# A change to a kernel

A Trainium2 kernel in raw Bass. Each change is traced through the code before it is run; then its result is given, and at the end why.

## The inputs

From the reference program:

~~~python
D_MODEL = 1024
BATCH = 1
SEQ = 256
DEPTH = 2
GRID_W = 64
CTX_LEN = 256
ROPE_THETA = 10000.0
NORM_EPS = 1e-6
SUBLN_EPS = 1e-5
LN_EPS = 1e-5
Q_BLOCK = 128
A_GROUPS = 8
A_WIDTH = D_MODEL // 2
A_GROUP_DIM = A_WIDTH // A_GROUPS
A_CHUNK = 128
B_HEADS = 4
B_HEAD_DIM = 64
B_V_DIM = 2 * B_HEAD_DIM
B_WIDTH = B_HEADS * B_V_DIM
B_QK = B_HEADS * 2 * B_HEAD_DIM
EVEN_IN = 3 * A_WIDTH + 2 * B_QK + 2 * B_WIDTH
EVEN_MIX = A_WIDTH + B_WIDTH
EVEN_SPLITS = (A_WIDTH, 2 * A_WIDTH, 3 * A_WIDTH, 3 * A_WIDTH + B_QK,
               3 * A_WIDTH + 2 * B_QK, 3 * A_WIDTH + 2 * B_QK + B_WIDTH)
C_HEADS = 8
C_NOPE = 128
C_ROPE = 64
C_V = 128
C_Q_RANK = 256
C_KV_RANK = 128
C_WIDTH = C_HEADS * C_V
ODD_IN = C_Q_RANK + C_KV_RANK + C_ROPE + C_WIDTH
ODD_SPLITS = (C_Q_RANK, C_Q_RANK + C_KV_RANK, C_Q_RANK + C_KV_RANK + C_ROPE)
N_EVEN = (DEPTH + 1) // 2
N_ODD = DEPTH // 2
F32 = jnp.float32
GLA_HEADS = 4
GLA_VW = D_MODEL // 2
GLA_DV = GLA_VW // GLA_HEADS
GLA_LORA = 16
def setup_inputs(seed=0):
    out = dict(first_inputs(seed))
    for name, value in second_inputs(seed + 1).items():
        if name != "x":
            out[name + "_2"] = value
    return out
def setup_inputs(seed=0):
    import zlib
    import numpy as np
    out = dict(_drawn_inputs(seed))
    spreads = {}
    factors = {'norm_w': 4.775,
     'ada_b': 3.534,
     'a_bs': 7.172,
     'a_ln_w': 7.886,
     'a_ln_b': 8.0,
     'b_lq1': 4.838,
     'b_lk1': 2.781,
     'b_lq2': 200.0,
     'b_lk2': 4.395,
     'b_subln_w': 6.906,
     'c_q_norm_w': 8.0,
     'c_kv_norm_w': 8.0,
     'gla_a_b_2': 4.827,
     'gla_norm_g_2': 4.761,
     'rwkv_w2_2': 8.0,
     'rwkv_a0_2': 3.099,
     'rwkv_k_k_2': 3.323,
     'rwkv_lnx_g_2': 2.803,
     'rwkv_lnx_b_2': 4.949}
    for name, (base, spread) in spreads.items():
        noise = np.random.default_rng([zlib.crc32(name.encode()), seed]).standard_normal(out[name].shape)
        drawn = base * np.exp(spread * noise) if base else spread * noise
        out[name] = __import__('jax').numpy.asarray(drawn.astype(out[name].dtype))
    for name, factor in factors.items():
        out[name] = (out[name] * factor).astype(out[name].dtype)
    return out
~~~

## The kernel

This version passes the check below. Parts that the changes do not touch are left out, as marked.

~~~python
import math
from contextlib import ExitStack, contextmanager
import numpy as np
import concourse.bass as bass
from concourse import mybir
F32 = mybir.dt.float32
F32R = mybir.dt.float32r
BF16 = mybir.dt.bfloat16
U32 = mybir.dt.uint32
ALU = mybir.AluOpType
ACT = mybir.ActivationFunctionType
AX_X = mybir.AxisListType.X
P = 128
D = 1024
KC = D // P
T = 256
TC = 512
SLOT = 2048
SLOTS = 4
WB = SLOT // KC
PARTS = 4
PART = SLOT // PARTS
BANK = 512
BANKS = 8
A_W, A_G = 512, 8
B_H, B_D, B_V = 4, 64, 128
C_H, C_N, C_R, C_V, C_Q, C_KV = 8, 128, 64, 128, 256, 128
G_H, G_K, G_V, G_LORA, G_TAU = 4, 64, 128, 16, 16.0
# ... lines 29 to 49 left out
def constants():
    i = np.arange(P)
    tiles = lambda a: np.concatenate([a[:P], a[P:]], -1)
    parts = {
        "ident": np.eye(P),
        "ones": np.ones((P, P)),
        "headones": (i[:, None] // 64 == i[None, :] // 64) * 1.0,
# ... lines 57 to 62 stand in the diff
    parts["axcos"], parts["axsin"] = tiles(ca), tiles(sa)
    c, s = rope_tables(S_D)
    parts["cosA"], parts["sinA"] = tiles(c), tiles(s)
    c, s = rope_tables(I_D)
    parts["cosI"], parts["sinI"] = tiles(c), tiles(s)
    q = np.arange(T)
# ... lines 69 to 71 left out
    at, off = {}, 0
    for name, a in parts.items():
        at[name] = (off, a.shape[1])
        off += a.shape[1]
    return np.concatenate(list(parts.values()), 1).astype(np.float32), at
def masks():
# ... lines 78 to 87 left out
    at, off = {}, 0
    for name, x in parts.items():
        at[name] = (off, x.shape[1])
        off += x.shape[1]
    return np.concatenate(list(parts.values()), 1).astype(np.uint32), at
CONST, CONST_AT = constants()
# ... lines 94 to 104 left out
ROW_AT, _o = {}, 0
for _n, _w in ROWS:
    ROW_AT[_n] = (_o, _w)
    _o += _w
NROWS = _o
class Steps:
    def __init__(self, sem):
        self.sem, self.n = sem, 0
    def step(self, ins):
        ins.then_inc(self.sem, 1)
        self.n += 1
        return self.n
    def settle(self, eng, n=None):
        eng.wait_ge(self.sem, self.n if n is None else n)
def spread(ap, axis, n):
    a = ap.unsqueeze(axis)
    shape = list(a.shape)
    shape[axis] = n
    return a.broadcast_to(shape)
class Core:
    def __init__(self, nc, ctx, dram):
# ... lines 126 to 128 left out
        self.ident = self.sb("ident", [P, P])
        self.cols = self.sb("cols", [P, COLS2])
        self.ring = [self.sb(f"ring{s}", [P, SLOT]) for s in range(SLOTS)]
        self.bank = [ctx.enter_context(nc.psum_tensor(f"bank{b}", [P, BANK], F32)) for b in range(BANKS)]
        self.landed = [self.sem(f"weights_landed{s}") for s in range(SLOTS)]
        self.filled = self.sem("bank_filled")
        self.drained = {"act": self.sem("act_drained"), "dve": self.sem("dve_drained")}
# ... lines 136 to 138 left out
        self.hi_ready, self.lo_ready, self.consumed = self.sem("w_hi_ready"), self.sem("w_lo_ready"), self.sem("w_consumed")
        self.nparts = 0
        self.split_ahead = 0
        self.ndrained = {"act": 0, "dve": 0}
# ... lines 143 to 148 left out
        self.free_at = []
        self.fed = 0
        self.taken = 0
    def sb(self, name, shape, dt=F32):
        self.made[name] = self.made.get(name, 0) + 1
        if self.made[name] > 1:
            name = f"{name}_{self.made[name]}"
        return self.ctx.enter_context(self.nc.sbuf_tensor(name, shape, dt))
# ... lines 157 to 162 left out
    def sem(self, name):
        return self.whole.enter_context(self.nc.semaphore(name))
    def col(self, name, i=0, n=1):
        o = COL_AT[name][0] + i
        return self.cols[:, o:o + n] if o < COLS2 else self.cols1[:, o - COLS2:o - COLS2 + n]
    def feed(self, sync, count):
        end = min(len(self.plan), self.taken_before + count + SLOTS)
        while self.fed < end:
            b = self.fed
            if b >= SLOTS:
                sync.wait_ge(*self.free_at[b - SLOTS])
            src, n = self.plan[b]
            dst = self.ring[b % SLOTS][:, 0:n]
            if len(src.shape) == 3:
                dst = dst.rearrange("p (k n) -> p k n", k=src.shape[1])
            sync.dma_start(dst, src).then_inc(self.landed[b % SLOTS], 16)
            self.fed += 1
    def ask_root(self, dve, x, scale, eps, src=None):
        dve.tensor_scalar(x, x if src is None else src, scale, eps, ALU.mult, ALU.add).then_inc(self.radicand, 1)
# ... lines 182 to 191 left out
    def take(self, pe):
        b = self.taken
        pe.wait_ge(self.landed[b % SLOTS], 16 * (b // SLOTS + 1))
# ... lines 195 to 198 left out
class Fills:
    def __init__(self, k, owners):
        self.k, self.owners = k, owners
        self.base = k.nfilled
        self.dbase = dict(k.ndrained)
        seen = dict(self.dbase)
        self.count = []
        for o in owners:
            seen[o] += 1
            self.count.append((o, seen[o]))
        k.ndrained.update(seen)
    def bank(self, n):
        return self.k.bank[n % BANKS]
    def wait_free(self, pe, n):
        if n >= BANKS:
            owner, count = self.count[n - BANKS]
            pe.wait_ge(self.k.drained[owner], count)
    def wait_drained(self, eng, n):
        owner, count = self.count[n]
        eng.wait_ge(self.k.drained[owner], count)
    def fill(self, ins):
        ins.then_inc(self.k.filled, 1)
        self.k.nfilled += 1
    def wait_full(self, eng, n):
        eng.wait_ge(self.k.filled, self.base + n + 1)
# ... lines 224 to 246 stand in the diff
        act.wait_ge(k.landed[b % SLOTS], 16 * (b // SLOTS + 1))
        if g >= PARTS:
            act.wait_ge(k.consumed, g - PARTS + 1)
        act.activation(k.hi[g % PARTS][:, 0:n], src, ACT.Copy).then_inc(k.hi_ready, 1)
    def low(self, eng, h):
        k, g = self.k, self.h0 + h
# ... lines 253 to 256 left out
        eng.tensor_tensor(k.lo[g % PARTS][:, 0:n], src, k.hi[g % PARTS][:, 0:n].bitcast(F32), ALU.subtract).then_inc(k.lo_ready, 1)
    def parts(self, pe, h):
        k, g, w = self.k, self.h0 + h, self.widths[h // PARTS]
        pe.wait_ge(k.hi_ready, g + 1)
        pe.wait_ge(k.lo_ready, g + 1)
# ... lines 262 to 265 left out
    def wait_done(self, eng, h):
        eng.wait_ge(self.k.consumed, self.h0 + h + 1)
class Ahead:
    def __init__(self, k):
        self.split = Split(k, [k.plan[k.taken][1] // KC], ahead=True)
        k.split_ahead = PARTS
    def high(self, act):
        for h in range(PARTS):
            self.split.high(act, h)
# ... lines 275 to 287 stand in the diff
                seen[owner(b, i)] += 1
            counts.append(dict(seen))
        k.ndrained.update(seen)
        if beside:
            beside.begin(counts, loaded, 16 * len(loads))
        @block.tensor
        def _(pe):
            if norm:
                norm.tensor(pe)
            for b in range(n):
# ... lines 298 to 303 stand in the diff
                    w = split.parts(pe, PARTS * b + part)
                    if norm and b == 0:
                        norm.wait_chunk(pe, KC // PARTS * (part + 1) - 1)
                    for i, (kind, arg) in enumerate(outs(b)):
                        bank = k.bank[4 * (b % 2) + i]
                        groups = [(0, widths[b])] if kind == "token" else arg
# ... lines 310 to 322 left out
        def program(name, eng):
# ... lines 324 to 326 left out
            for b in range(-1, n):
                for h in range(PARTS * (b + 1), PARTS * (b + 2)):
                    if h < PARTS * n and act:
                        split.high(eng, h)
                    if h < PARTS * n and low:
                        split.low(eng, h)
                if norm and b == -1 and name != "pool":
                    (norm.scalar if act else norm.vector)(eng)
                if b >= 0 and name != "pool":
                    for i in range(len(outs(b))):
# ... lines 337 to 342 stand in the diff
        def _(act):
            program("act", act)
        @block.vector
# ... lines 346 to 348 left out
        def _(pool):
            program("pool", pool)
        @block.sync
# ... lines 352 to 358 stand in the diff
    if kind == "act":
        return eng.activation(dst, src, func)
    return eng.tensor_copy(dst, src)
def plan_columns(k, w, c0, c1):
    for c in range(c0, c1, WB):
        n = min(WB, c1 - c)
        k.plan.append((w.rearrange("(k p) n -> p k n", p=P)[:, :, c:c + n], KC * n))
def setup(k):
# ... lines 367 to 371 left out
    with nc.Block() as block:
# ... lines 373 to 379 left out
        def _(act):
            o = CONST_AT["ident"][0]
            act.dma_start(k.ident[:, :], d["const"][:, o:o + P]).then_inc(loaded, 16)
            o = CONST_AT["ones"][0]
            act.dma_start(k.ones[:, :], d["const"][:, o:o + P]).then_inc(loaded, 16)
# ... lines 385 to 411 stand in the diff
                pe.wait_ge(ready, 2)
                for b in range(n):
                    if 2 <= b < KC + 2:
                        rms.sum(pe, b - 2)
                    if b >= MOD_BANKS:
                        pe.wait_ge(k.drained["dve"], k.ndrained["dve"] + b - MOD_BANKS + 1)
                    for part in range(PARTS):
                        hi, lo = split.parts(pe, PARTS * b + part)
                        for c in range(KC // PARTS):
                            cc = KC // PARTS * part + c
                            pe.matmul(k.bank[b % MOD_BANKS][0:4, 0:WB], parts[:, cc, :], hi[:, c, :], start=(cc == 0), stop=False,
                                      skip_group_check=True)
# ... lines 424 to 438 stand in the diff
                    if b < n:
                        for part in range(PARTS):
# ... lines 441 to 465 stand in the diff
        self.squared, self.summed, self.scaled, self.rounded, self.ready = (
            k.sem(f"{s}_{layer}") for s in ("squared", "summed", "scaled", "rounded", "normed"))
        self.rstd = rstd[:, 0:tokens]
    def square(self, act, c):
        act.activation(self.work[:, c, 0:self.tokens], self.k.h[:, c, 0:self.tokens], ACT.Square).then_inc(self.squared, 1)
    def sum(self, pe, c):
        pe.wait_ge(self.squared, c + 1)
        mm = pe.matmul(self.k.bank[7][:, 0:self.tokens], self.k.ones[:, :], self.work[:, c, 0:self.tokens], start=(c == 0), stop=(c == KC - 1))
        if c == KC - 1:
            mm.then_inc(self.summed, 1)
    def stats(self, dve):
        k = self.k
        dve.wait_ge(self.summed, 1)
        k.ask_root(dve, self.rstd, 1.0 / D, 1e-6, k.bank[7][:, 0:self.tokens])
# ... lines 480 to 486 stand in the diff
            k.root(act, self.rstd)
        done = []
        for c in range(KC + 1):
            if c < KC:
                act.wait_ge(self.scaled, c + 1)
                x = self.work[:, c, 0:self.tokens]
                if self.layer is None:
                    k.act.step(act.activation(x, x, ACT.Copy, scale=k.col("final_w", c)))
                else:
                    for s in range(self.tokens // T):
                        o = self.work[:, c, s * T:s * T + T]
                        k.act.step(act.activation(o, o, ACT.Identity, bias=k.mod[:, self.layer, c, s:s + 1],
                                                  scale=k.mod[:, self.layer, 8 + c, s:s + 1]))
                done.append(k.act.n)
            if c >= 1:
                k.act.settle(act, done[c - 1])
                act.activation(self.out[0][:, c - 1, 0:self.tokens], self.work[:, c - 1, 0:self.tokens], ACT.Copy).then_inc(self.rounded, 1)
    def vector(self, dve):
        k, n = self.k, self.tokens
# ... lines 506 to 511 stand in the diff
            if c >= 2:
                dve.wait_ge(self.rounded, c - 1)
                dve.tensor_tensor(lo[:, c - 2, 0:n], self.work[:, c - 2, 0:n], hi[:, c - 2, 0:n].bitcast(F32), ALU.subtract).then_inc(self.ready, 1)
    def wait_chunk(self, pe, c):
        pe.wait_ge(self.ready, c + 1)
def alone(k, norm):
    with k.nc.Block() as block:
        k.begin()
        ahead = Ahead(k)
# ... lines 521 to 537 left out
class EarlySquares:
    def __init__(self, k, rms, name):
        self.k, self.rms = k, rms
        n = rms.tokens
        self.sq, self.acc = k.sb(f"sq_{name}", [P, 2, n]), k.sb(f"sq_acc_{name}", [P, n])
        self.squared, self.added = k.sem(f"chunks_squared_{name}"), k.sem(f"squares_added_{name}")
    def begin(self, counts, loaded, n_loaded):
        self.steps = self.k.dve.n
        self.drained = [c["dve"] for c in counts]
    def tensor(self, pe, b):
        if b < KC // 2:
            return
        k, bank = self.k, self.k.bank[7][:, 0:self.rms.tokens]
        pe.wait_ge(self.added, KC - 3)
        pe.matmul(bank, k.ones[:, :], self.acc[:, :], start=True, stop=False)
        for j in range(2):
            pe.wait_ge(self.squared, KC - 1 + j)
            mm = pe.matmul(bank, k.ones[:, :], self.sq[:, j, :], start=False, stop=j == 1)
        mm.then_inc(self.rms.summed, 1)
    def scalar(self, act, b):
        k, n = self.k, self.rms.tokens
        act.wait_ge(k.dve.sem, self.steps + n // T * (b + 1))
        act.wait_ge(k.drained["dve"], self.drained[b])
        if b:
            act.wait_ge(self.added, 2 * b - 1)
        for j in range(2):
            act.activation(self.sq[:, j, :], k.h[:, 2 * b + j, 0:n], ACT.Square).then_inc(self.squared, 1)
    def vector(self, dve, b):
        if b == KC // 2 - 1:
            return
        dve.wait_ge(self.squared, 2 * b + 2)
        if b == 0:
            dve.tensor_tensor(self.acc[:, :], self.sq[:, 0, :], self.sq[:, 1, :], ALU.add).then_inc(self.added, 1)
        else:
            for j in range(2):
                dve.wait_ge(self.added, 2 * b - 1 + j)
                dve.tensor_tensor(self.acc[:, :], self.acc[:, :], self.sq[:, j, :], ALU.add).then_inc(self.added, 1)
    def gpsimd(self, pool, b):
        pass
class Totals:
    def __init__(self, k, name):
        self.k = k
        self.acc = k.small_f32[:, KC * T:(KC + 2) * T].rearrange("p (c t) -> p c t", c=2)
        self.summed, self.added = k.sem(f"ln_totals_{name}"), k.sem(f"pairs_added_{name}")
    def begin(self, counts, loaded, n_loaded):
        self.counts = counts
    def tensor(self, pe, b):
        if b < KC // 2:
            return
        k = self.k
        pe.wait_ge(self.added, 2)
        for j in range(2):
            pe.matmul(k.bank[6][:, 0:T], k.ones[:, :], self.acc[:, j, :], start=j == 0, stop=False)
        pe.wait_ge(k.drained["dve"], self.counts[b - 1]["dve"])
        for j in range(2):
            mm = pe.matmul(k.bank[6][:, 0:T], k.ones[:, :], k.y[:, KC - 2 + j, :], start=False, stop=j == 1)
        mm.then_inc(self.summed, 1)
    def scalar(self, act, b):
        pass
    def vector(self, dve, b):
        k, y = self.k, self.k.y
        if b < KC // 2 - 1:
            at = slice(2 * b + 2, 2 * b + 4)
            k.dve.step(dve.tensor_tensor(y[:, at, :], k.xh[:, at, :].bitcast(F32), k.xl[:, at, :].bitcast(F32), ALU.add))
        if b in (1, 2):
            dve.wait_ge(k.drained["dve"], self.counts[b]["dve"])
            if b == 2:
                dve.wait_ge(self.added, 1)
            dve.tensor_tensor(self.acc, y[:, 0:2, :] if b == 1 else self.acc, y[:, 2 * b:2 * b + 2, :], ALU.add).then_inc(self.added, 1)
    def gpsimd(self, pool, b):
        pass
def project_out(k, src, tokens, update, name, beside):
    per = 2 if tokens == T else 1
    outs = [("feature", [(0, P), (P, 2 * P)])] if per == 2 else [("feature", [(0, P)]), ("feature", [(P, 2 * P)])]
    project(k, src, tokens, [WB] * (D // WB), lambda b: outs,
            lambda kind, eng, b, i, bank: update(eng, 2 * b + i, bank), lambda b, i: "dve", beside=beside)
def to_feature_major(k, jobs, name, project_next=False):
# ... lines 615 to 617 left out
    with nc.Block() as block:
        k.begin()
        ahead = Ahead(k) if project_next else None
# ... lines 621 to 659 left out
def rope_axial(eng, k, x, cos, sin, heads, tmp, S=None):
    S = S or k.pool
# ... lines 662 to 666 left out
    for s in range(2):
        for e in range(2):
            S.step(eng.tensor_tensor(t4[:, :, s, e, :], x4[:, :, s, 1 - e, :], spread(s4[:, s, e, :], 1, heads), ALU.mult))
    S.settle(eng)
    x3, t3 = x.rearrange("p (h d) -> p h d", h=heads), tmp.rearrange("p (h d) -> p h d", h=heads)
# ... lines 672 to 684 stand in the diff
        self.rms = rms
        self.k, self.proj, self.wsT, self.row, self.const, self.mix, self.lam = k, proj, wsT, row, const, mix, lam
        self.tmp = mix[:, 0, A_W:2 * A_W]
        self.vn = mix[:, 1:3, A_W:2 * A_W]
        self.lprod = mix[:, 3, A_W:A_W + 2 * B_D]
        self.stats = k.sb("stats", [P, 4, 6])
        self.mean = k.sb("mean", [P, 4, 2])
        self.rstd = k.sb("rstd", [P, 4])
        self.lsum = k.sb("lsum", [P, 2])
        self.normed, self.mixed, self.gated, self.lams = (k.sem(n) for n in ("v_normed", "v_mixed", "gated", "lambda_sums"))
    def begin(self, counts, loaded, n_loaded):
        self.counts, self.loaded, self.n_loaded = counts, loaded, n_loaded
# ... lines 697 to 710 left out
    def scalar(self, act, b):
        if b == 4:
            act.wait_ge(self.lams, 1)
            act.activation(self.lsum[:, :], self.lsum[:, :], ACT.Exp).then_inc(self.lams, 1)
            self.k.root(act, self.rstd[:, :])
    def gpsimd(self, pool, b):
        if b < 10:
            return
        k = self.k
        m, c0 = (b - 10) // 2, (3 * A_W, 4 * A_W)[b % 2]
        pool.wait_ge(self.loaded, self.n_loaded)
        pool.wait_ge(k.drained["dve"], self.counts[9]["dve"])
        cos, sin = self.const("axcos")[:, m * B_D:m * B_D + B_D], self.const("axsin")[:, m * B_D:m * B_D + B_D]
        rope_axial(pool, k, self.proj[:, m, c0:c0 + 512], cos, sin, 2 * B_H, self.tmp)
        k.pool.settle(pool)
    def norm(self, dve, m):
        S, x = self.k.dve, self.vn[:, m % 2, :]
# ... lines 728 to 733 left out
        dve.tensor_tensor(x, x, self.row("a_ln_b"), ALU.add).then_inc(self.normed, 1)
    def gate(self, dve, m):
        S, out = self.k.dve, self.mix[:, m, 0:A_W]
# ... lines 737 to 748 left out
    def vector(self, dve, b):
        k, S = self.k, self.k.dve
        if b == 4:
            dve.wait_ge(self.loaded, self.n_loaded)
            dve.wait_ge(self.rms.ready, KC)
# ... lines 754 to 756 left out
            dve.wait_ge(k.drained["act"], self.counts[3]["act"])
# ... lines 758 to 769 left out
        if m == -1:
            self.norm(dve, 1)
            dve.wait_ge(k.drained["act"], self.counts[5]["act"])
# ... lines 773 to 781 left out
def diff_attention(k, proj, qT, kT, row, nlam, mix):
# ... lines 783 to 794 left out
    combined, turned, turned_out = k.sem("combined"), k.sem("turned"), k.sem("turned_out")
# ... lines 796 to 913 left out
def attention(k, units, n_keys, scores_of, value_of, scale, bias_of, store, name):
# ... lines 915 to 922 left out
    normed, turned, turned_out = k.sem(f"normed_{name}"), k.sem(f"turned_{name}"), k.sem(f"turned_out_{name}")
    mixed, stored = k.sem(f"attended_{name}"), k.sem(f"stored_{name}")
    bank = lambda u: k.bank[(0, 1, 6, 7)[u % 4]][:, 0:n_keys]
    with nc.Block() as block:
        k.begin()
        ahead = Ahead(k)
# ... lines 929 to 953 left out
        def _(act):
            ahead.high(act)
            for u in range(N + 2):
                if u < N:
# ... lines 958 to 961 left out
                    act.activation(prob[:, u % 3, :], src, ACT.Exp, bias=mx[:, u % 3:u % 3 + 1],
                                   scale=scale if bias_of is None else 1.0,
# ... lines 964 to 1006 left out
def odd_project(k, xn, cq, ckv, zT, norm):
    def outs(b):
# ... lines 1009 to 1011 left out
    def store(name, eng, b, i, bank):
# ... lines 1013 to 1149 left out
def first_block(k):
    nc, d = k.nc, k.d
    h = k.h
    def residual(layer):
        def update(dve, n, bank):
            for s in range(2):
                c, o, which = (n, h[:, n, s * T:s * T + T], s) if layer == 0 else (n + s, h[:, n + s, 0:T], 0)
                ins = dve.scalar_tensor_tensor(out=o, in0=bank[:, s * T:s * T + T], scalar=k.mod[:, layer, 16 + c, which:which + 1],
                                               in1=o, op0=ALU.mult, op1=ALU.add)
                if s == 0:
                    k.dve.step(ins)
# ... lines 1161 to 1176 stand in the diff
            modulation(k, rms)
            with k.room():
                proj = k.sb("proj", [P, 4, 7 * A_W])
# ... lines 1180 to 1186 stand in the diff
                for c0, dst in ((3 * A_W, qT), (4 * A_W, kT)):
                    for m in range(4):
                        jobs.append(([proj[:, m, c0 + P * f:c0 + P * f + P] for f in range(4)], dst[:, :, m * P:m * P + P]))
# ... lines 1190 to 1196 left out
            rms = RmsNorm(k, 1, TC, rstd, "sums")
            project_out(k, mixT, TC, residual(0), "even", EarlySquares(k, rms, "even"))
        with k.room():
# ... lines 1200 to 1202 left out
            with k.room():
                xn = k.sb("xn1_hi", [P, KC, TC], F32R), k.sb("xn1_lo", [P, KC, TC], F32R)
# ... lines 1205 to 1230 left out
            def store(dve, unit, bank):
# ... lines 1232 to 1243 left out
            rms = RmsNorm(k, None, T, rstd, "sums", (k.xh, k.xl))
# ... lines 1245 to 1249 left out
class LayerNorm:
    def __init__(self, k, g, b, name, work, totalled):
        self.k, self.g, self.b, self.totalled = k, g, b, totalled
        self.y = k.y
        self.work, self.mean, self.rstd = work[:, 0:KC, :], work[:, KC, :], work[:, KC + 1, :]
        if not k.norms:
            k.ln_sems = [k.sem(s) for s in ("ln_summed", "ln_centred", "ln_squared", "ln_scaled", "ln_rounded", "ln_ready")]
        self.summed, self.centred, self.squared, self.scaled, self.rounded, self.ready = k.ln_sems
        self.before, self.chunks = k.norms, KC * k.norms
        k.norms += 1
    def tensor(self, pe):
        k = self.k
        for c in range(KC):
            pe.wait_ge(self.squared, self.chunks + c + 1)
            mm = pe.matmul(k.bank[7][:, 0:T], k.ones[:, :], self.work[:, c, :], start=(c == 0), stop=(c == KC - 1))
        mm.then_inc(self.summed, 1)
# ... lines 1266 to 1281 left out
    def final(self, act):
        k = self.k
        k.root(act, self.rstd)
        for c in range(KC):
            act.wait_ge(self.scaled, self.chunks + c + 1)
            x = self.work[:, c, :]
            act.activation(x, x, ACT.Identity, bias=k.col(self.b[0], self.b[1] + c), scale=k.col(self.g[0], self.g[1] + c)).then_inc(self.rounded, 1)
    def vector(self, dve, final=False):
        k, S = self.k, self.k.dve
# ... lines 1291 to 1295 left out
        dve.wait_ge(self.summed, self.before + 1)
        dve.wait_ge(self.centred, self.chunks + KC)
        k.ask_root(dve, self.rstd, 1.0 / D, 1e-5, k.bank[7][:, 0:T])
        for c in range(KC + 2):
            if c < KC:
                dve.tensor_tensor(self.work[:, c, :], self.y[:, c, :], self.rstd, ALU.mult).then_inc(self.scaled, 1)
            if c >= 2 and not final:
                dve.wait_ge(self.rounded, self.chunks + c - 1)
                dve.tensor_tensor(k.xl[:, c - 2, :], self.work[:, c - 2, :], k.xh[:, c - 2, :].bitcast(F32), ALU.subtract).then_inc(self.ready, 1)
# ... lines 1305 to 1315 left out
def recurrent_project(k, b, loads, beside):
    whole = [("feature", [(0, P), (P, 2 * P)])]
    kinds = {"lora": [("feature", [(64, 160), (0, 64)])], "gal": [("feature", [(0, G_LORA)])], "raw": whole, "gq": whole, "gk": whole,
             "gv": [("token", 0), ("token", 1)], "gg": [("token", 0), ("token", 1)]}
    def store(kind, eng, blk, i, bank):
        name = RECURRENT[blk][0]
        both = bank[:, :].rearrange("p (a t) -> p a t", a=2)
# ... lines 1323 to 1332 left out
    project(k, (k.xh, k.xl), T, [n for _, n in RECURRENT], lambda blk: kinds[RECURRENT[blk][0]], store,
            lambda blk, i: "dve" if blk < 2 else "act", loads=loads, beside=beside)
class Preparation:
    def __init__(self, k, b, const):
        self.k, self.b, self.const = k, b, const
        self.shifted, self.lora, self.low, self.gates, self.logs, self.scans, self.cums, self.exps, self.norm_sq, self.norm_sum = (
            k.sem(n) for n in ("lora_shifted", "lora_ready", "low_rank_done", "gates_ready", "gla_logs", "gla_scans", "decay_sums",
                               "exps", "kk_squared", "kk_summed"))
    def begin(self, counts, loaded, n_loaded):
        self.counts, self.loaded, self.n_loaded = counts, loaded, n_loaded
# ... lines 1343 to 1405 left out
    def gpsimd(self, pool, blk):
        pass
    def shift(self, dve, c0, c1):
        k, S, x, d = self.k, self.k.dve, self.b["raw"], self.b["shift"]
# ... lines 1410 to 1416 left out
    def vector(self, dve, blk):
        k, b, S, const = self.k, self.b, self.k.dve, self.const
# ... lines 1419 to 1497 left out
            S.step(dve.scalar_tensor_tensor(out=A(b["at"]), in0=A(kk), scalar=-1.0, in1=A(b["la"]), op0=ALU.mult, op1=ALU.mult))
# ... lines 1499 to 1507 left out
def chunk_matrices(k, b, mask):
# ... lines 1509 to 1511 left out
    kinds = [("XT", "bt", "at", "joinT1", 8), ("LT", "bt", "at", "before", 8), ("X", "at", "bt", "join1", 8),
# ... lines 1513 to 1559 left out
    for _ in levels:
# ... lines 1561 to 1613 left out
    outs, outs_out = k.sem("chunk_outputs"), k.sem("chunk_outputs_drained")
    rows = lambda h: slice(64 * (h % 2), 64 * (h % 2) + 64)
# ... lines 1616 to 1701 left out
                S.step(dve.tensor_tensor(b["S"][:, :, :], b["S"][:, :, :], spread(b["gdec"][:, :, last], 2, P), ALU.mult))
                S.settle(dve)
                dve.wait_ge(s3, 2 * c + 1)
                dve.tensor_tensor(b["S"][:, :, :], b["S"][:, :, :], k.bank[5][:, 0:2 * P].rearrange("p (f e) -> p f e", f=2),
                                  ALU.add).then_inc(s3_out, 1)
# ... lines 1707 to 1799 left out
        const = lambda name: cpart[:, P + 2:P + 2 + T]
# ... lines 1801 to 1804 left out
        mix = k.sb("mix2", [P, 2, D])
# ... lines 1806 to 1891 left out
    def __init__(self, k, b, const, norm, work):
        self.k, self.b, self.const, self.norm = k, b, const, norm
        flat = work.rearrange("p c t -> p (c t)")
        self.relu = flat[:, 0:6 * T].rearrange("p (n m t) -> p n m t", n=3, m=2)
        self.tmp, self.tmp_pool = flat[:, 6 * T:8 * T], flat[:, 8 * T:10 * T]
        self.best = k.sb("best8", [P, 2, 8])
        self.rotated, self.turned, self.turned_out, self.scored, self.rectified, self.used, self.q_pool, self.q_dve, self.q_turned = (
            k.sem(n) for n in ("index_rotated", "index_turned", "index_turned_out", "index_scored", "rectified", "relu_used",
                               "q_rotated_pool", "q_rotated_dve", "q_turned"))
    def begin(self, counts, loaded, n_loaded):
        self.counts, self.loaded, self.n_loaded = counts, loaded, n_loaded
    def bank(self, n):
        return self.k.bank[(2, 6, 7, 3)[n % 4]]
# ... lines 1905 to 1977 left out
    def gpsimd(self, pool, blk):
        if blk != 6:
            return
        b, const = self.b, self.const
        pool.wait_ge(self.loaded, self.n_loaded)
        pool.wait_ge(self.norm.ready, self.norm.chunks + KC)
        pool.wait_ge(self.k.drained["act"], self.counts[4]["act"])
        rotate_halves(pool, self.k.pool, b["q"][:, :, 0:WB], 2, const("cosA"), const("sinA"), self.tmp_pool, self.q_pool)
# ... lines 1986 to 1998 left out
        S, const, best = self.k.dve, self.const, self.best
# ... lines 2000 to 2005 left out
        for _ in range(TOPK // 8):
# ... lines 2007 to 2019 left out
        k, b, const, S = self.k, self.b, self.const, self.k.dve
# ... lines 2021 to 2090 left out
STEPS = ROUND * PAIR
POOL_ROUNDS = 5
HALF_J = P_N // 2
GROUP = 4
# ... lines 2095 to 2104 left out
class Peer:
    def __init__(self, k, layer, hidden, qT, keys, iota):
        self.k, self.layer, self.hidden, self.qT, self.keys = k, layer, hidden, qT, keys
# ... lines 2108 to 2125 left out
        at = 0
# ... lines 2127 to 2151 left out
        self.b0, self.h0 = k.taken, k.nparts
# ... lines 2153 to 2158 left out
        slot = (self.b0 + s) % SLOTS
# ... lines 2160 to 2165 left out
        slot = (self.b0 + s) % SLOTS
# ... lines 2167 to 2315 left out
    def select(self, dve):
        k, S = self.k, self.k.dve
# ... lines 2318 to 2335 left out
        for m in range(2):
# ... lines 2337 to 2343 left out
            rows, cols = v16[:, m, 0:16:2, :], v16p[:, 1:16:2, :]
# ... lines 2345 to 2366 left out
        S, gate = self.k.dve, self.gate
# ... lines 2368 to 2374 left out
        k, S = self.k, self.k.dve
# ... lines 2376 to 2387 left out
    def onehots(self, dve, phase, r, n):
        g = n % 2
        at = bass.ds(r * (STEPS * GROUP) + n * GROUP, GROUP)
# ... lines 2391 to 2428 left out
    def vector(self, dve):
# ... lines 2430 to 2468 left out
        for q in range(KC // 2):
            at = slice(2 * q, 2 * q + 2)
            k.dve.step(dve.tensor_tensor(y[:, at, :], k.xh[:, at, :].bitcast(F32), k.xl[:, at, :].bitcast(F32), ALU.add))
        k.dve.settle(dve)
        dve.wait_ge(k.consumed, self.h0 + 4 * ROUNDS * ROUND * PARTS)
        for q in range(KC // 2):
            at = slice(2 * q, 2 * q + 2)
            dve.scalar_tensor_tensor(out=y[:, at, :], in0=y[:, at, :], scalar=DN_ALPHA,
                                     in1=k.bank[q][:, :].rearrange("p (c t) -> p c t", c=2), op0=ALU.mult, op1=ALU.add).then_inc(self.updated, 1)
    def gpsimd(self, pool):
        with pool.Fori(0, POOL_ROUNDS) as r:
            for s in range(ROUND):
                for q in range(PARTS):
                    self.low(pool, r, s, q)
        pool.wait_ge(self.applied, 2 * HALF_J)
        pool.memset(self.k.ones, 1.0).then_inc(self.ones_ready, 1)
    def load_slot(self, sync, side, r, s, j):
        k = self.k
        slot = (self.b0 + s) % SLOTS
        sync.wait_ge(k.lo_ready, r * (ROUND * PARTS) + (self.h0 + PARTS * (s + 1) - ROUND * PARTS))
        sync.dma_start(k.ring[slot][:, :].rearrange("p (j n) -> p j n", j=PAIR), peer_source(k, self.layer, side, j)).then_inc(k.landed[slot], 16)
# ... lines 2490 to 2506 left out
        norm = LayerNorm(k, ("mix_g", 8 * layer), ("mix_b", 8 * layer), f"mix{layer}", view(HALF_J, KC + 2), totalled)
# ... lines 2508 to 2533 left out
    for c0, c1 in recurrent_columns():
# ... lines 2535 to 2538 left out
    for c0, c1 in ((kw, end), (qi, kw), (kv, qi), (q, kv)):
# ... lines 2540 to 2542 left out
def second_block(k, out):
# ... lines 2544 to 2552 left out
    norm = LayerNorm(k, ("ffn_g", 8), ("ffn_b", 8), "ffn1", k.sb("ln_work", [P, KC + 2, T]), totalled)
    stored = k.sem("out_stored")
    with nc.Block() as block:
# ... lines 2556 to 2567 left out
        def _(sync):
            for c in range(0, KC, 2):
                sync.wait_ge(norm.rounded, norm.chunks + c + 2)
                sync.dma_start(out.rearrange("(k p) t -> p k t", p=P)[:, c:c + 2, :], norm.work[:, c:c + 2, :]).then_inc(stored, 16)
# ... lines 2572 to 2580 stand in the diff
    plan_columns(k, d["odd_w_in"], C_Q + C_KV + C_R, C_Q + C_KV + C_R + D)
    for g in range(2):
        k.plan.append((d["c_wq_b"].rearrange("(k p) n -> p k n", p=P)[:, :, 768 * g:768 * g + 768], 2 * 768))
    k.plan.append((d["c_wkv_b"], SLOT))
    plan_columns(k, d["odd_w_out"], 0, D)
# ... lines 2586 to 2601 left out
def lay_out(inputs):
# ... lines 2603 to 2610 left out
    cond = np.stack([columns(f["c"][0]), columns(f["c_ctx"])], -1).reshape(P, 16)
# ... lines 2612 to 2637 left out
~~~

## The check

Each version is built for the chip and then run in the instruction-level simulator with its race detector on. The run must end, and the outputs must be finite and agree with the reference within bounds. A version can fail by a data race, a semaphore race, a deadlock, NaN or inf, wrong values, a read of memory that it has not written, or a refusal by the build. The simulator fills memory that was never written with NaN and refuses most reads of bytes that still belong to an earlier tile. The race detector takes semaphore waits and drains, with what follows from them, as order. Queue order serves between TensorE's matmuls and transposes, except in the row-tile case below; on another engine it does not order a compute instruction's write after an earlier compute instruction's read, whatever the distance. It also counts as data races, when nothing orders them, two engines on one PSUM bank and 32-partition quadrant, reads included; two matmuls from different row tiles of one tiling mode into one bank and quadrant; and two Pool instructions in which different Q7 cores both read or both write the same 16 partitions, the cores being counted from each operand's start partition. A wait on an engine's compute instruction covers its earlier compute instructions. Most reads of SBUF or PSUM bytes last written under another tensor's name are refused, padding included.

## Change 1, to the kernel above

~~~diff
--- before.py
+++ after.py
@@ -57,6 +57,7 @@
         "iota": np.tile(i, (P, 1)) * 1.0,
         "iota16": np.tile(np.arange(16), (P, 1)) * 1.0,
         "headsel": (i[:, None] // 64 == np.arange(2)[None, :]) * 1.0,
+        "modsel": (i[:, None] % 32 == np.arange(24)[None, :]) * 1.0,
         "within": np.tile((np.arange(T) % CH != 0) * 1.0, (P, 1)),
     }
     ca, sa = axial_tables()
@@ -224,23 +225,30 @@
     def drain(self, n, ins):
         ins.then_inc(self.k.drained[self.owners[n]], 1)
 class Split:
-    def __init__(self, k, widths, ahead=False):
+    def __init__(self, k, widths, ahead=False, between=None):
         self.k, self.widths = k, widths
-        self.b0, self.h0 = k.taken, k.nparts
+        self.h0 = k.nparts
+        self.slots = [k.taken + b for b in range(len(widths))]
         self.done_before = 0
         if ahead:
             return
-        k.taken += len(widths)
         k.nparts += PARTS * len(widths)
-        k.free_at += [(k.lo_ready, self.h0 + PARTS * (b + 1)) for b in range(len(widths))]
+        freed = [(k.lo_ready, self.h0 + PARTS * (b + 1)) for b in range(len(widths))]
+        if between:
+            self.slots = [k.taken + b for b in between.blocks]
+            between.split, between.slots = self, [k.taken + b for b in between.own]
+            order = sorted(zip(between.blocks + between.own, freed + between.freed()))
+            freed = [at for _, at in order]
+        k.taken += len(freed)
+        k.free_at += freed
         self.done_before = k.split_ahead
         k.split_ahead = 0
     def source(self, h):
-        b = self.b0 + h // PARTS
+        b = self.slots[h // PARTS]
         n = self.widths[h // PARTS] * KC // PARTS
         return self.k.ring[b % SLOTS][:, (h % PARTS) * n:(h % PARTS) * n + n], n
     def high(self, act, h):
-        k, b, g = self.k, self.b0 + h // PARTS, self.h0 + h
+        k, b, g = self.k, self.slots[h // PARTS], self.h0 + h
         if h < self.done_before:
             return
         src, n = self.source(h)
@@ -275,13 +283,13 @@
     def low(self, pool):
         for h in range(PARTS):
             self.split.low(pool, h)
-def project(k, x, tokens, widths, outs, store, owner, low_on="pool", norm=None, loads=(), beside=None):
+def project(k, x, tokens, widths, outs, store, owner, low_on="pool", norm=None, loads=(), beside=None, between=None):
     nc = k.nc
     n = len(widths)
     loaded = k.sem(f"loaded{k.taken}") if loads else None
     with nc.Block() as block:
         k.begin()
-        split = Split(k, widths)
+        split = Split(k, widths, between=between)
         counts, seen = [], dict(k.ndrained)
         for b in range(n):
             for i in range(len(outs(b))):
@@ -298,6 +306,8 @@
                 if b >= 2:
                     for name in ("act", "dve"):
                         pe.wait_ge(k.drained[name], counts[b - 2][name])
+                if between:
+                    between.tensor(pe, b)
                 if beside:
                     beside.tensor(pe, b)
                 for part in range(PARTS):
@@ -337,6 +347,8 @@
                         if owner(b, i) == name:
                             split.wait_done(eng, PARTS * b + PARTS - 1)
                             store(name, eng, b, i, k.bank[4 * (b % 2) + i]).then_inc(k.drained[name], 1)
+                if between and b >= 0:
+                    {"act": between.scalar, "dve": between.vector, "pool": between.gpsimd}[name](eng, b)
                 if beside and b >= 0:
                     {"act": beside.scalar, "dve": beside.vector, "pool": beside.gpsimd}[name](eng, b)
         @block.scalar
@@ -352,7 +364,7 @@
         def _(sync):
             for dst, src in loads:
                 sync.dma_start(dst, src).then_inc(loaded, 16)
-            k.feed(sync, n)
+            k.feed(sync, n + (len(between.own) if between else 0))
             if loads:
                 sync.wait_ge(loaded, 16 * len(loads))
 def copy(kind, eng, dst, src, func=ACT.Copy):
@@ -385,27 +397,31 @@
             act.dma_start(k.h[:, :, 0:T], d["xT"].rearrange("(k p) t -> p k t", p=P)).then_inc(loaded, 16)
             act.dma_start(k.h[:, :, T:TC], d["ctxT"].rearrange("(k p) t -> p k t", p=P)).then_inc(loaded, 16)
             act.wait_ge(loaded, 96)
+def weigh_scale(k, dve, layer):
+    scale = k.mod[:, layer, 8:16, :]
+    k.dve.step(dve.scalar_tensor_tensor(out=scale, in0=scale, scalar=1.0, in1=spread(k.col("norm_w", 8 * layer, 8), 2, 2),
+                                        op0=ALU.add, op1=ALU.mult))
 def modulation(k, rms):
     nc = k.nc
-    n = 24
+    n = 12
+    cond = k.padded[:, :, 30:32]
     with k.room():
-        cond = k.sb("silu_cond", [P, KC, 2])
         parts = k.sb("cond_parts", [P, KC, 4], F32R)
         rowed = k.sb("mod_rows", [4, n, WB])
-        ready, turned = k.sem("cond_ready"), k.sem("mod_turned")
+        ready, turned = k.sem("cond_ready"), k.mod_turned
         with nc.Block() as block:
             k.begin()
             split = Split(k, [WB] * n)
             @block.scalar
             def _(act):
-                k.act.step(act.activation(cond[:, :, :].rearrange("p k c -> p (k c)"), k.col("cond", 0, 16), ACT.Silu))
+                k.act.step(act.activation(cond, k.col("cond", 0, 16).rearrange("p (k c) -> p k c", c=2), ACT.Silu))
                 k.act.settle(act)
                 act.activation(parts[:, :, 0:2], cond[:, :, :], ACT.Copy).then_inc(ready, 1)
                 for h in range(PARTS * n):
                     split.high(act, h)
                     if h % PARTS == PARTS - 1 and 1 <= h // PARTS <= KC:
                         rms.square(act, h // PARTS - 1)
-                    if h == PARTS * (KC + 4) - 1:
+                    if h == PARTS * (KC + 3) - 1:
                         k.root(act, rms.rstd)
             @block.tensor
             def _(pe):
@@ -424,15 +440,16 @@
                             mm = pe.matmul(k.bank[b % MOD_BANKS][0:2, 0:WB], parts[:, cc, 0:2], lo[:, c, :], start=False,
                                            stop=(cc == KC - 1), skip_group_check=True)
                         split.done(mm)
-                for layer in range(2):
-                    pe.wait_ge(k.drained["dve"], k.ndrained["dve"] + 12 * (layer + 1))
-                    for f in range(24):
-                        mm = pe.transpose(k.bank[layer][:, 4 * f:4 * f + 4], rowed[:, 12 * layer + f // 2, (f % 2) * P:(f % 2) * P + P],
-                                          k.ident[0:4, 0:4])
-                    mm.then_inc(turned, 1)
+                pe.wait_ge(k.drained["dve"], k.ndrained["dve"] + n)
+                for f in range(24):
+                    mm = pe.transpose(k.bank[0][:, 4 * f:4 * f + 4], rowed[:, f // 2, (f % 2) * P:(f % 2) * P + P], k.ident[0:4, 0:4])
+                mm.then_inc(turned, 1)
             @block.vector
             def _(dve):
                 S = k.dve
+                for c0 in (0, 32):
+                    S.step(dve.memset(k.padded[:, :, c0:c0 + 30], 0.0))
+                S.settle(dve)
                 dve.wait_ge(ready, 1)
                 dve.tensor_tensor(parts[:, :, 2:4], cond[:, :, :], parts[:, :, 0:2].bitcast(F32), ALU.subtract).then_inc(ready, 1)
                 for b in range(n + 1):
@@ -441,25 +458,65 @@
                             split.low(dve, PARTS * b + part)
                     if b >= 1:
                         split.wait_done(dve, PARTS * b - 1)
-                        if b == KC + 3:
+                        if b == KC + 2:
                             rms.stats(dve)
                         dve.tensor_copy(rowed[:, b - 1, :], k.bank[(b - 1) % MOD_BANKS][0:4, 0:WB]).then_inc(k.drained["dve"], 1)
-                for layer in range(2):
-                    dve.wait_ge(turned, layer + 1)
-                    bank = k.bank[layer][:, 0:96].rearrange("p (f q c) -> p f q c", q=2, c=2)
-                    mod = k.mod[:, layer, :, :]
-                    S.step(dve.tensor_tensor(mod, bank[:, :, 0, :], spread(k.col("ada_b", 24 * layer, 24), 2, 2), ALU.add))
-                    S.settle(dve)
-                    S.step(dve.tensor_tensor(mod, mod, bank[:, :, 1, :], ALU.add))
-                    S.settle(dve)
-                    scale = k.mod[:, layer, 8:16, :]
-                    S.step(dve.scalar_tensor_tensor(out=scale, in0=scale, scalar=1.0, in1=spread(k.col("norm_w", 8 * layer, 8), 2, 2),
-                                                    op0=ALU.add, op1=ALU.mult))
+                dve.wait_ge(turned, 1)
+                bank = k.bank[0][:, 0:96].rearrange("p (f q c) -> p f q c", q=2, c=2)
+                mod = k.mod[:, 0, :, :]
+                S.step(dve.tensor_tensor(mod, bank[:, :, 0, :], spread(k.col("ada_b", 0, 24), 2, 2), ALU.add))
+                S.settle(dve)
+                S.step(dve.tensor_tensor(mod, mod, bank[:, :, 1, :], ALU.add))
+                S.settle(dve)
+                weigh_scale(k, dve, 0)
             @block.sync
             def _(sync):
                 k.feed(sync, n)
         k.ndrained["dve"] += n
 MOD_BANKS = BANKS - 1
+PADDED = 62
+class Deferred:
+    COUNT = 12
+    def __init__(self, k):
+        self.k = k
+        self.blocks = [0, 1] + [2 * b - 1 for b in range(2, self.COUNT + 2)]
+        self.own = [2 * j + 2 for j in range(self.COUNT)]
+        self.summed, self.kept = k.sem("ada_summed"), k.sem("ada_kept")
+    def freed(self):
+        return [(self.summed, j + 1) for j in range(self.COUNT)]
+    def source(self, j):
+        return self.k.ring[self.slots[j] % SLOTS][:, :].rearrange("p (k n) -> p k n", k=KC)
+    def bank(self, j):
+        return self.k.bank[4 * (j % 2) + 3][:, WB:2 * WB]
+    def tensor(self, pe, b):
+        j = b - 2
+        if not 0 <= j < self.COUNT:
+            return
+        k = self.k
+        slot = self.slots[j]
+        pe.wait_ge(k.landed[slot % SLOTS], 16 * (slot // SLOTS + 1))
+        if j >= 2:
+            pe.wait_ge(self.kept, j - 1)
+        at = 30 - 2 * j
+        for c in range(KC):
+            g = slice(32 * (c % 4), 32 * (c % 4) + 32)
+            mm = pe.matmul(self.bank(j)[g, :], k.padded[:, c, at:at + 32], self.source(j)[:, c, :], start=c < 4, stop=c >= 4,
+                           skip_group_check=True)
+        mm.then_inc(self.summed, 1)
+    def scalar(self, act, b):
+        pass
+    def vector(self, dve, b):
+        j = b - 2
+        if 0 <= j < self.COUNT:
+            self.split.wait_done(dve, PARTS * b + PARTS - 1)
+            rows = self.k.mod_rows[:, :]
+            if j == 0:
+                dve.tensor_copy(rows, self.bank(j)).then_inc(self.kept, 1)
+            else:
+                dve.wait_ge(self.kept, j)
+                dve.tensor_tensor(rows, rows, self.bank(j), ALU.add).then_inc(self.kept, 1)
+    def gpsimd(self, pool, b):
+        pass
 class RmsNorm:
     def __init__(self, k, layer, tokens, rstd, early, out=None, work=None):
         self.k, self.layer, self.tokens, self.out, self.work, self.early = k, layer, tokens, out, work, early
@@ -480,7 +537,23 @@
     def squares(self, act):
         pass
     def tensor(self, pe):
-        pass
+        if self.layer != 1:
+            return
+        k = self.k
+        for q in range(2):
+            mm = pe.matmul(k.bank[4][:, 24 * q:24 * q + 24], k.mod_rows[:, q * P:q * P + P], k.modsel[:, :], start=True, stop=True)
+        mm.then_inc(k.mod_turned, 1)
+    def modulate(self, dve):
+        k, S = self.k, self.k.dve
+        mod = k.mod[:, 1, :, :]
+        dve.wait_ge(k.mod_turned, 2)
+        by_half = lambda x, q: x.rearrange("p (j q) c -> p j q c", q=2)[:, :, q, :]
+        for q in range(2):
+            S.step(dve.tensor_tensor(by_half(mod, q), k.bank[4][:, 24 * q:24 * q + 24].rearrange("p (j c) -> p j c", c=2),
+                                     by_half(spread(k.col("ada_b", 24, 24), 2, 2), q), ALU.add))
+        S.settle(dve)
+        weigh_scale(k, dve, 1)
+        S.settle(dve)
     def scalar(self, act):
         k = self.k
         if self.early == "sums":
@@ -506,6 +579,8 @@
         hi, lo = self.out
         if self.early == "sums":
             self.stats(dve)
+        if self.layer == 1:
+            self.modulate(dve)
         for c in range(KC + 2):
             if c < KC:
                 dve.tensor_tensor(self.work[:, c, 0:n], k.h[:, c, 0:n], self.rstd, ALU.mult).then_inc(self.scaled, 1)
@@ -672,13 +747,13 @@
     S.step(eng.tensor_tensor(x3, x3, spread(cos, 1, heads), ALU.mult))
     S.settle(eng)
     S.step(eng.tensor_tensor(x3, x3, t3, ALU.add))
-def even_project(k, xn, proj, norm, beside, loads):
+def even_project(k, xn, proj, norm, beside, loads, between):
     kinds = ["gelu"] * 4 + ["silu"] * 2 + ["copy"] * 6 + ["silu"] * 2
     def store(name, eng, b, i, bank):
         func = {"gelu": ACT.Gelu, "silu": ACT.Silu, "copy": ACT.Copy}[kinds[b]]
         return copy(name, eng, proj[:, i, b * WB:b * WB + WB], bank[:, 0:WB], func)
     project(k, xn, TC, [WB] * 14, lambda b: [("token", m) for m in range(TC // P)], store,
-            lambda b, i: "dve" if kinds[b] == "copy" else "act", norm=norm, beside=beside, loads=loads)
+            lambda b, i: "dve" if kinds[b] == "copy" else "act", norm=norm, beside=beside, loads=loads, between=between)
 SPATIAL_AT = 7
 class SpatialGating:
     def __init__(self, k, proj, wsT, row, const, mix, lam, rms):
@@ -1161,16 +1236,21 @@
             return ins
         return update
     with k.room():
-        rows = k.sb("rows", [P, NROWS])
+        rows = k.sb("rows", [P, ROW_AT["gla_g"][0]])
         consts = k.sb("consts", [P, 2 * 128])
         wsT = k.sb("wsT", [P, A_G, P])
         row = lambda name, n=None: rows[:, ROW_AT[name][0]:ROW_AT[name][0] + (n or ROW_AT[name][1])]
         const = lambda name: consts[:, 0:128] if name == "axcos" else consts[:, 128:256]
         o = CONST_AT["axcos"][0]
-        loads = [(rows[:, :], d["rows"].partition_broadcast(P)), (consts[:, :], d["const"][:, o:o + 256]), (wsT[:, :, :], d["a_wsT"])]
+        loads = [(rows[:, :], d["rows"][0:ROW_AT["gla_g"][0]].partition_broadcast(P)), (consts[:, :], d["const"][:, o:o + 256]), (wsT[:, :, :], d["a_wsT"])]
         nlam = k.sb("nlam", [P, 16])[:, 0:1]
         rstd = k.sb("rms_rstd", [P, TC])
         k.mod = k.sb("mod", [P, 2, 24, 2])
+        k.mod_rows = k.sb("mod_rows1", [P, WB])
+        k.mod_turned = k.sem("mod_turned")
+        k.padded = k.sb("cond_parts", [P, KC, PADDED])
+        k.modsel = k.sb("modsel", [P, 24])
+        loads.append((k.modsel[:, :], d["const"][:, CONST_AT["modsel"][0]:CONST_AT["modsel"][0] + 24]))
         with k.room():
             mix = k.sb("mix", [P, 4, D])
             rms = RmsNorm(k, 0, TC, rstd, "stats", work=mix.rearrange("p m n -> p (m n)").rearrange("p (c t) -> p c t", c=KC))
@@ -1180,7 +1260,7 @@
                 with k.room():
                     xn = k.sb("xn_hi", [P, KC, TC], F32R), k.sb("xn_lo", [P, KC, TC], F32R)
                     rms.out = xn
-                    even_project(k, xn, proj, rms, SpatialGating(k, proj, wsT, row, const, mix, nlam, rms), loads)
+                    even_project(k, xn, proj, rms, SpatialGating(k, proj, wsT, row, const, mix, nlam, rms), loads, Deferred(k))
                 qT = k.sb("qT", [P, B_H, TC])
                 kT = k.sb("kT", [P, B_H, TC])
                 jobs = []
@@ -2572,9 +2652,12 @@
             sync.wait_ge(stored, 16 * (KC // 2))
 def plan_weights(k):
     d = k.d
-    for layer in range(2):
-        plan_columns(k, d["ada_w"][layer], 0, 3 * D)
-    plan_columns(k, d["even_w_in"], 0, 7 * A_W)
+    plan_columns(k, d["ada_w"][0], 0, 3 * D)
+    plan_columns(k, d["even_w_in"], 0, WB)
+    for b in range(1, 14):
+        plan_columns(k, d["even_w_in"], WB * b, WB * b + WB)
+        if b <= Deferred.COUNT:
+            plan_columns(k, d["ada_w"][1], WB * b - WB, WB * b)
     plan_columns(k, d["even_w_out"], 0, D)
     plan_columns(k, d["odd_w_in"], 0, C_Q)
     plan_columns(k, d["odd_w_in"], C_Q, C_Q + C_KV + C_R)
~~~

### Trace

1. The hunks, in order.
- constants: adds `modsel`, [128, 24].
- `Split`: ring index via `slots`; with `between`, `free_at` interleaves `lo_ready` and `ada_summed` entries.
- `project`: hooks `between.tensor/vector`; `feed` count becomes n + 12.
- `modulation`: n = 12, layer 0 only; `cond` moves into `k.padded[:, :, 30:32]`; memsets of columns 0:30 and 32:62; `stats` at b = 10; `root` after h = 43.
- `Deferred`: 12 blocks of `ada_w[1]`, matmuls into bank 3 or 7, columns 256:512; DVE sums into `mod_rows`; semaphores `ada_summed`, `ada_kept`.
- `RmsNorm.tensor` and `modulate` for layer 1: bank 4, columns 0:48, `mod_turned`.
- `first_block`: `rows` shrinks; new `mod_rows1`, `cond_parts` (padded), `modsel`.
- `plan_weights`: interleaved order.

2. Does the plan match `blocks` and `own`? The plan relative to the start of `even_project` is e0, e1, a0, e2, a1, ..., e12, a11, e13. So e_b sits at 2b-1 for b ≥ 2 (e2 = 3, e13 = 25) and a_j at 2j+2 (a0 = 2, a11 = 24). `blocks = [0, 1] + [2 * b - 1 for b in range(2, 14)]` and `own` give the same numbers, 26 in all, equal to the `feed` count 14 + 12. Sorting keys are distinct, so `free_at` lines up.

3. Can the ring deadlock? The load at position p waits on the release of p-4. For e_b that is e_(b-2), released by `lo_ready`. For a_j (j ≥ 2) it is a_(j-2), `(self.summed, j - 1)`, given by PE at trip b = j. PE needs a_j at trip j+2, later. a0 waits on an `ada_w[0]` block of `modulation`, already released. Sync order: a_j precedes e_(j+2) and needs only PE trip j to start; PE trip j needs a_(j-2) landed, `kept ≥ j-3` and drains of block j-2, all from earlier positions. Position 4 (a1) waits on e0's low parts. No cycle forms. The slot a_j is read only by PE matmuls, and `summed` rides the last of them.

4. `modulation` with n = 12. Squares: h//4 = 1..8 gives chunks 0..7. PE sums at b = 2..9, so `summed` comes at PE trip 9. DVE at b = 10 issues lows of block 10, waits consumption of block 9, then `stats`. ACT runs `root` after h = 43. High h = 43 needs `consumed ≥ 40`, block 9 finished, which needs DVE lows of trip 9 only. DVE lows of block 10 need highs 40..43, issued before `root`. Block 11's highs follow `root`, and DVE asks for them at b = 11, after `stats`. The chain resolves. Banks are `b % 7`, bank 7 stays with `rms.sum`; the transposes into bank 0 wait `drained ≥ base + 12`.

5. Who writes `k.padded`? ACT writes 30:32, DVE memsets 0:30 and `32:62` (c0 = 32, width 30, `PADDED = 62`). The bytes are disjoint and in SBUF. The name `cond_parts` occurs twice; `sb` renames the second. The window `at:at + 32` runs from 30:62 (j = 0) to 8:40 (j = 11), inside the tensor, and puts `cond` at output rows 2j, 2j+1.

6. The deferred accumulation flags. c = 0..3 go to quadrants 0..3 with `start=True`; c = 4..7 add. The Trainium skill, "PSUM — Partial Sum Buffer", states that a first matmul clears the written-bits of the whole bank on the quadrants it writes, and that quadrants are independent. The four groups therefore do not disturb each other. All eight precede block b's own matmuls on PE, so block b's start on the same bank clears bits only after the deferred sum is complete; the data in 256:512 stays. Operands are F32, K = 128, M = 32, N = 256, output starts at partitions 0/32/64/96, as column tiles require.

7. Bank sharing on the PE side. j = b-2 has the parity of b, so `bank(j)` is bank `4 * (b % 2) + 3`, the bank of token output i = 3 (columns 0:256). Before writing, PE waits `drained` of block b-2 for both engines and `kept ≥ j - 1`, the DVE read of j-2. For j = 2: `kept ≥ 1` is the copy of j = 0. PE writes are ordered behind earlier readers. PE trip b+2 waits `kept ≥ j+1`; for j = 10, 11 no trip b+2 exists.

8. Bank sharing on the reader side. The Trainium skill, "PSUM — Partial Sum Buffer", states that a ScalarE read and a VectorE read on one bank and quadrant collide even on disjoint columns. Kinds: b = 0..3 gelu, 4..5 silu, 6..11 copy, 12..13 silu; only copy is owned by DVE. At b = 2 (j = 0): ACT does `split.wait_done(eng, 11)` and then `store` for i = 0..3, reading `k.bank[3][:, 0:WB]` at i = 3. DVE in `Deferred.vector` does `self.split.wait_done(dve, PARTS * b + PARTS - 1)`, the same `consumed` value, then `dve.tensor_copy(rows, self.bank(j))` on bank 3, columns 256:512, all 128 partitions.

9. Does anything order those two reads? DVE's earlier instructions at trip 2: lows only if DVE is the low engine, and `low_on="pool"` is the default in `even_project`. `norm.vector` ran at b = -1. `beside.vector` comes after `between.vector` in a trip, and its printed waits on `drained["act"]` are `counts[3]` at b = 4 and `counts[5]` later, none ahead of trip 2's copy and none covering block 2 in time. `Deferred.vector` has no wait on `k.drained["act"]`. In the other direction, ACT's stores at b = 2 wait on `consumed` only; its highs for block 3 wait `landed` and `consumed`, which derive from PE and the loads. PE sees `kept ≥ 1` first at trip 4, and ACT's store of block 2 precedes any wait on block 4's parts being consumed: highs of block 3 need consumption of block 2 alone. No wait on `kept` reaches ACT before the read. The two reads of bank 3 are unordered. The same holds for b = 3 (bank 7), 4, 5, 12, 13; at b = 6..11 both reads are on DVE.

10. `mod_rows` chain. j = 0 copies all [128, 256]; each later j waits `kept ≥ j`. Each (row, column) gets its block j plus zeros from the others. Ordered.

11. Layer 1 turn. `modsel[p, n] = (p % 32 == n)` sums the four quadrants; output column n = 2j+c, half q gives feature 2j+q, matching `by_half`. The second `start=True` clears bits only. `mod_turned` is 1 after `modulation`, 2 here, and DVE waits 2. Bank 4 is next written at trip 1, or at b = 0 not at all (banks 0..3); PE passes `norm.wait_chunk` at b = 0, which follows `modulate` on DVE. ACT reads `k.mod` after `scaled`, issued after `S.settle`. The lines of the layer-1 projection are left out.

12. `rows` cut at `gla_g`: `ROWS` is left out; growth in SBUF is about 3 KiB less that cut, and the total cannot be formed.

13. Weighing. Indices, flags and semaphore counts close. The fault that stands is step 9: ACT and DVE reading bank 3 on the same quadrants at b = 2, released by the same `consumed` value with no wait between them, present on every schedule and met before any output exists. The forecast is a data race, a PSUM bank conflict.

Verdict before the run: it fails with a data race (chance of passing: 7 in 100).

### Result

The version failed with a data race.

~~~text
PsumBankConflict: PSUM bank conflict (core 0): Activation READ(bank3) and the earlier DVE READ(bank3) both use PSUM bank 3, partitions 0-31, and nothing orders them: the earlier instruction is DVE instruction #85 and engine Activation is only synchronized with DVE instructions through #84.
Prior Instruction I-2704 : DVE TensorCopy wait:S[w_consumed]>=60 out=[dt.float32@mod_rows1_set:[[256, 128], [1, 256]]] in=[dt.float32@bank3_set+256:[[512, 128], [1, 256]]]  update:S[ada_kept]++1
Current Instruction I-2512 : ACT Activation wait:S[w_consumed]>=60 out=[dt.float32@proj_set+11264:[[14336, 128], [1, 256]]] in=[dt.float32@bank3_set:[[512, 128], [1, 256]], 0, 1, 0] func=ActivationFunctionType.Gelu  update:S[act_drained]++1
~~~

## Trying a fix

Step 9 found it: `ada_kept` marks DVE's copy of `bank3_set+256`, `Gelu` marks ACT's store from bank 3, and `w_consumed` >= 60 releases both. DVE needs an order after ACT's store; `counts[b]`, handed to `Deferred`, supplies it for every such block, 3, 4, 5, 12 and 13 included.

~~~diff
--- before.py
+++ after.py
@@ -299,4 +299,6 @@
         if beside:
             beside.begin(counts, loaded, 16 * len(loads))
+        if between:
+            between.counts = counts
         @block.tensor
         def _(pe):
@@ -510,4 +512,5 @@
         if 0 <= j < self.COUNT:
             self.split.wait_done(dve, PARTS * b + PARTS - 1)
+            dve.wait_ge(self.k.drained["act"], self.counts[b]["act"])
             rows = self.k.mod_rows[:, :]
             if j == 0:
~~~

DVE now reads the deferred half only after ACT's last store of that block; `kept` already carries that read to PE before the bank is reused. ACT's stores of block b need no DVE work of trip b, and its wait on `lams` comes after them, so no cycle forms. Left-out lines may hide a second fault: the banks of `SpatialGating`, the SBUF total, or a load that spans `headsel` and `within`, now separated by `modsel`. Chance of passing: 72 in 100.

The patched version passed the check.

The run confirms that the added wait closes the conflict and that the simulator finds no second fault; the version was not run on a chip. It is a real order, so it cures the fault. "`kept` already carries that read to PE before the bank is reused" is false for b = 12 and 13, where the end of the block does. The risks that the forecast placed in left-out lines did not show.

## Why change 1 failed

The rule is in the Trainium skill, "PSUM — Partial Sum Buffer": two engines on one bank and quadrant at the same time collide, read against read and on disjoint columns too. Before the change the stores of `project` gave each bank one reader per block, `owner(b, i)`.

A chip would be harmed when the reads overlap: that page reports status 1004 and mostly wrong data for colliding readers (not run here).

The trace in hindsight. Steps 8 and 9 decided it, and both hold.

Step 3's rule that e_b waits on e_(b-2) is false for e0, e1 and e2: e2, at position 3, waits on position -1, the last `ada_w[0]` block of `modulation`, and e0 and e1 wait on earlier ones, all by `lo_ready`. The verdict does not turn on it.

Step 9 rested on left-out lines of `SpatialGating.vector`; the message confirms that no wait there orders the two reads at b = 2. For b = 3, 4, 5, 12 and 13 no message was printed, so the same claim there still rests on those lines. Steps 11 and 12 rested on left-out lines too; the patched version, which adds only the wait and the `counts` it needs, settles the layer-1 turn, the `rows` cut and SBUF space for the simulator.

To carry over. When a change parks a second result in unused columns of a PSUM bank, list every engine that reads or writes that bank while either result is in use. Any two accesses from different engines to one bank and quadrant need an order through semaphores, direct or by way of another engine, since disjoint columns still collide. A common semaphore value that releases both gives no such order.
